# A change to a kernel

A Trainium2 kernel in Tile. Each change is traced through the code before it is run; then its result is given, and at the end why.

## The inputs

From the reference program:

~~~python
D_MODEL = 1024
BATCH = 1
SEQ = 512
DEPTH = 1
N_ATTN_HEADS = 8
HEAD_DIM = 64
ATTN_WIDTH = N_ATTN_HEADS * HEAD_DIM
DILATED_PATTERNS = ((128, 1), (512, 4), (2048, 16))
SPAN = 128
MAX_DILATION = 16
PAD_MULT = MAX_DILATION * SPAN
LRU_WIDTH = D_MODEL // 2
N_LRU_BLOCKS = 8
LRU_BLOCK = LRU_WIDTH // N_LRU_BLOCKS
CONV_WIDTH = 4
LRU_C = 8.0
MIX_WIDTH = ATTN_WIDTH + LRU_WIDTH
IN_WIDTH = 3 * ATTN_WIDTH + 2 * LRU_WIDTH
D_FF = 4 * D_MODEL
NORM_EPS = 1e-6
D_MIX = D_MODEL
GLA_WIDTH = D_MIX // 2
S5_WIDTH = D_MIX - GLA_WIDTH
GLA_HEADS = 4
GLA_DV = GLA_WIDTH // GLA_HEADS
GLA_DK = GLA_DV // 2
GLA_LOWRANK = 16
GLA_TAU = 16.0
GLA_CHUNK = 64
S5_CH = 16
S5_GROUPS = S5_WIDTH // S5_CH
S5_STATE = 64
DT_MIN = 1e-3
DT_MAX = 1e-1
N_EXPERTS = 32
TOP_K = 4
D_FF_2 = D_MODEL
SWIGLU_ALPHA = 1.702
SWIGLU_LIMIT = 7.0
MOE_BLOCK = 128
EPS = 1e-6
Q_COLS = GLA_HEADS * GLA_DK
K_COLS = GLA_HEADS * GLA_DK
V_COLS = GLA_WIDTH
G_COLS = GLA_WIDTH
A_COLS = GLA_LOWRANK
def setup_inputs(seed=0):
    out = dict(first_inputs(seed))
    for name, value in second_inputs(seed + 1).items():
        if name != "x":
            out[name + "_2"] = value
    return out
def setup_inputs(seed=0):
    import zlib
    import numpy as np
    out = dict(_drawn_inputs(seed))
    spreads = {}
    factors = {'b_rgate': 8.0,
     'b_igate': 4.831,
     'ffn_post_g_2': 5.256,
     'gla_norm_g_2': 3.123,
     's5_lambda_re_2': 8.0,
     's5_log_dt_2': 3.152,
     's5_b_re_2': 2.979,
     's5_b_im_2': 3.029,
     's5_c_re_2': 3.108,
     's5_c_im_2': 3.003,
     's5_glu_b_2': 8.0,
     'router_b_2': 3.352,
     'exp_b_gu_2': 8.0,
     'exp_b_down_2': 8.0}
    for name, (base, spread) in spreads.items():
        noise = np.random.default_rng([zlib.crc32(name.encode()), seed]).standard_normal(out[name].shape)
        drawn = base * np.exp(spread * noise) if base else spread * noise
        out[name] = __import__('jax').numpy.asarray(drawn.astype(out[name].dtype))
    for name, factor in factors.items():
        out[name] = (out[name] * factor).astype(out[name].dtype)
    return out
~~~

## The kernel

This version passes the check below. Parts that the changes do not touch are left out, as marked.

~~~python
import math
from contextlib import ExitStack
import concourse.bass as bass
import concourse.tile as tile
from concourse import mybir
from concourse.masks import make_identity
F32 = mybir.dt.float32
F32R = mybir.dt.float32r
BF16 = mybir.dt.bfloat16
I32 = mybir.dt.int32
U32 = mybir.dt.uint32
AF = mybir.ActivationFunctionType
# ... lines 13 to 17 left out
P = 128
D = 1024
T = 512
NT = T // P
KD = D // P
# ... lines 23 to 33 left out
    g.ps = ent(name="ps", bufs=2, space=PSUM)
# ... lines 35 to 43 left out
    return g.ps.tile([P, 512], F32, tag="mm", bufs=4, name=name)
def tr_tile(g, name):
    return g.ps.tile([P, 512], F32, tag="tr", bufs=2, name=name)
def sm_tile(g, name):
    return g.ps.tile([P, 512], F32, tag="sm", bufs=2, name=name)
def uid(g, s):
    g.n += 1
    return f"{s}_{g.n}"
# ... lines 52 to 77 left out
    for _ in first:
        for x in others:
            next(x, None)
def behind(g, after, before):
    g.tc.add_manual_dep(after.ins, before.name, mybir.DependencyInfo(mybir.DependencyClass.NoSync, mybir.DependencyReason.DATA), reason="in turn")
# ... lines 83 to 160 left out
    ps = mm_tile(g, name)
# ... lines 162 to 166 left out
class Head:
    def __init__(self, g, hT, wsrcs, name):
        self.g, self.hT, self.name, self.ps = g, hT, name, []
        self.n = [w.shape[-1] for w in wsrcs]
        self.src = [w.rearrange("(k p) n -> p k n", p=P) for w in wsrcs]
# ... lines 172 to 175 left out
    def fetch(self):
        j = len(self.st)
        if j < 4:
            self.st.append(fetch_w(self.g, self.src[j], KD, self.n[j]))
    def first(self):
# ... lines 181 to 188 left out
    def second(self):
        for j in range(4):
            ch_part(self.g, self.hT, self.w[j], self.ps[j], self.n[j], slice(256, 512))
            yield
def paced(gen, n):
    for _ in gen:
        for _ in range(n):
            yield
def lin_tok(g, aT, W, KT, done, tails=(2, 8), order=None, head=None, pace=1):
    order = order or range(KT)
    for nh in range(2):
        pss = [mm_tile(g, uid(g, "plt")) for _ in range(NT)]
        held = []
        for n, k in enumerate(order):
            if k % 2 == 0:
                src = W[k * P:(k + 2) * P, nh * 512:(nh + 1) * 512]
# ... lines 205 to 228 left out
        for i in range(NT):
# ... lines 230 to 234 left out
            if i == 1:
                after = paced(rests(2, 3), pace)
            abreast(chains[i - 1], chains[i], after)
            if i == 2:
                finished(after)
                after = head.gens[0] if head else iter(())
# ... lines 241 to 247 left out
def lin_v(g, hT, wsrc, v, tick=lambda: None):
    nc = g.nc
    for c in range(2):
        pss = [mm_tile(g, uid(g, "pv")) for i in range(2)]
        wp = []
        for kh in range(2):
            src = wsrc[kh * 512:(kh + 1) * 512, c * 256:(c + 1) * 256]
            wp.append(load_w(g, src.rearrange("(k p) n -> p k n", p=P), 4, 256))
        for i in range(NT):
            o = pss[i // 2][:, (i % 2) * 256:(i % 2 + 1) * 256]
            cs = slice(i * P, (i + 1) * P)
# ... lines 259 to 264 left out
class PostNorm:
    def __init__(self, g, pool, xsrc, gb, then, tag="m0", bufs=1, more=None):
        self.g, self.gb, self.xsrc, self.then, self.more = g, gb, xsrc, then, more
# ... lines 268 to 270 left out
    def fetch(self, i):
        if i < NT:
            pool = self.more if self.more and i >= 2 else self.g.xp
            self.xt[i] = pool.tile([P, D], F32, tag="xt", bufs=2, name=uid(self.g, "xt"))
            self.g.nc.sync.dma_start(self.xt[i], self.xsrc[i * P:(i + 1) * P, :])
# ... lines 276 to 285 left out
    def second(self, i, ps):
        g = self.g
        nc = g.nc
        ss, v = small(g, 1, "ps"), small(g, 1, "pv")
        square_sum(g, ps, ss)
        t = g.xp.tile([P, 512], F32, tag="t", bufs=1, name=uid(g, "t"))
        nc.vector.tensor_tensor(out=t, in0=ps, in1=self.gb[:, 512:], op=ALU.mult)
        yield
        nc.vector.scalar_tensor_tensor(out=v, in0=ss, scalar=1.0 / D, in1=self.v0[:, i:i + 1], op0=ALU.mult, op1=ALU.add)
        yield
        r = yield from rsqrt_steps(g, v, g.xp)
        xt = self.xt.pop(i)
        nc.vector.scalar_tensor_tensor(out=xt[:, :512], in0=self.m0[:, i, :], scalar=r, in1=xt[:, :512], op0=ALU.mult, op1=ALU.add)
        yield
        self.last = nc.vector.scalar_tensor_tensor(out=xt[:, 512:], in0=t, scalar=r, in1=xt[:, 512:], op0=ALU.mult, op1=ALU.add).ins
        yield
        yield from self.then(i, xt)
        if not self.more:
            self.fetch(i + 2)
def params(g):
# ... lines 306 to 318 left out
    pr = g.cst.tile([n, P], F32, name="pr")
# ... lines 320 to 322 left out
    for name, src, k in rows:
# ... lines 324 to 379 left out
def lru(g, pool, lin, rec):
# ... lines 381 to 383 left out
    for t, nm in ((wr, "w_rgate"), (wi, "w_igate")):
        nc.gpsimd.memset(t, 0.0)
        src = a[nm][0].rearrange("(t h) c d -> h c t d", h=2)
# ... lines 387 to 390 left out
    for m in range(4):
        xr = pool.tile([P, T + 3], F32, tag="xr", bufs=1, name=f"xr{m}")
        nc.gpsimd.memset(xr[:, 0:3], 0.0)
        ps = lin(12 + m, f"pxr{m}")
# ... lines 395 to 401 left out
        ps = lin(16 + m, f"pgr{m}")
# ... lines 403 to 405 left out
        pr, pi = mm_tile(g, f"pgr_{m}"), mm_tile(g, f"pgi_{m}")
# ... lines 407 to 409 left out
        nc.scalar.activation(tr, pr, AF.Tanh, bias=g.col["hb_r"][:, m:m + 1], scale=0.5)
        nc.scalar.activation(ti, pi, AF.Tanh, bias=g.col["hb_i"][:, m:m + 1], scale=0.5)
# ... lines 412 to 434 left out
def block1_mixer(g, ctx, x_out, hT, fill):
# ... lines 436 to 438 left out
    with tc.tile_pool(name="px", bufs=NT) as px:
# ... lines 440 to 470 left out
    def ahead():
        if len(sts) < len(order):
            sts.append(fetch_ch(g, tile_of(order[len(sts)])))
# ... lines 474 to 496 left out
        ps = mm_tile(g, uid(g, "psc"))
# ... lines 498 to 537 left out
        for _ in f:
            pass
    def aT(k, nh):
# ... lines 541 to 550 left out
def block1_mlp(g, ctx, x_in, hT, gpost, then, fill, first, head):
# ... lines 552 to 560 left out
    def aT(k, nh):
# ... lines 562 to 568 left out
        ps = first[m] if m < 4 else lin_ch(g, hT, w1[:, m * P:(m + 1) * P], f"pf{m}")
# ... lines 570 to 587 left out
def ada(g, pool, fin, rs, space=None):
# ... lines 589 to 604 left out
    quarters = lambda x: x.rearrange("(q n) -> q n", q=4)
# ... lines 606 to 613 left out
    def fetch():
        if len(sts) < len(todo):
            r, k = todo[len(sts)]
            sts.append(pool.tile([P, D], F32, tag="adaw", bufs=4, name=uid(g, "ada_w")) if space is None else space[len(sts) % 4])
            nc.sync.dma_start(sts[-1], a["ada_w_2"][0, k * P:(k + 1) * P, r * D:(r + 1) * D])
    for _ in range(ADA_N if space is None else ADA_M):
# ... lines 620 to 636 left out
ADA_R = 3
# ... lines 638 to 644 left out
def s5_prep(g, pool, s5d, blank):
    pend, n = [], 0
    for _ in s5_steps(g, pool, s5d, blank, lambda dst, src: pend.append((n, dst, src))):
        n += 1
        while pend and pend[0][0] + 2 < n:
            _, dst, src = pend.pop(0)
# ... lines 651 to 653 left out
    for _, dst, src in pend:
        g.nc.sync.dma_start(dst, src)
def s5_steps(g, pool, s5d, blank, later):
# ... lines 657 to 659 left out
    V, Q = nc.vector, nc.gpsimd
    zero = pool.tile([P, 1, P], F32, bufs=1, name="s5zero")
    Q.memset(zero, 0.0)
    for q in range(4):
        nc.gpsimd.dma_start(s5d[q, :, OFF["g1"]:OFF["g1"] + 1024].rearrange("p (g c) -> p g c", c=P), zero.to_broadcast([P, QG, P]))
    for dst in blank:
        n = dst.shape[0] // 32
        later(dst.rearrange("(p r) (h n) -> p (r h) n", p=P, n=P), zero.to_broadcast([P, n, P]))
# ... lines 668 to 682 left out
    V.tensor_tensor(out=th, in0=li, in1=dt, op=ALU.mult)
    V.tensor_tensor(out=t, in0=lr, in1=dt, op=ALU.mult)
# ... lines 685 to 687 left out
    V.scalar_tensor_tensor(out=r, in0=kf, scalar=-6.28125, in1=th, op0=ALU.mult, op1=ALU.add)
    V.scalar_tensor_tensor(out=r, in0=kf, scalar=-0.0019350051879882812, in1=r, op0=ALU.mult, op1=ALU.add)
    V.scalar_tensor_tensor(out=r, in0=kf, scalar=-3.0199159819567e-07, in1=r, op0=ALU.mult, op1=ALU.add)
    V.tensor_scalar(r, r, 3.1415925, -3.1415925, op0=ALU.min, op1=ALU.max)
    sn, cs = sm("sn"), sm("cs")
    nc.scalar.activation(sn, r, AF.Sin)
    V.scalar_tensor_tensor(out=t, in0=r, scalar=-1.0, in1=r, op0=ALU.mult, op1=ALU.max)
    V.tensor_scalar(t, t, -1.0, math.pi / 2, op0=ALU.mult, op1=ALU.add)
    nc.scalar.activation(cs, t, AF.Sin)
# ... lines 697 to 699 left out
    V.tensor_tensor(out=ar, in0=mag, in1=cs, op=ALU.mult)
    V.tensor_tensor(out=ai, in0=mag, in1=sn, op=ALU.mult)
# ... lines 702 to 705 left out
        V.tensor_tensor(out=t, in0=xr, in1=ar, op=ALU.mult)
        V.tensor_tensor(out=u, in0=xi, in1=ai, op=ALU.mult)
        V.tensor_tensor(out=pw[0][:, :, p], in0=t, in1=u, op=ALU.subtract)
        V.tensor_tensor(out=t, in0=xr, in1=ai, op=ALU.mult)
        V.tensor_tensor(out=u, in0=xi, in1=ar, op=ALU.mult)
        V.tensor_tensor(out=pw[1][:, :, p], in0=t, in1=u, op=ALU.add)
    yield
    fr, fi, den, x = sm("fr"), sm("fi"), sm("den"), sm("x")
    V.tensor_tensor(out=t, in0=lr, in1=lr, op=ALU.mult)
    V.tensor_tensor(out=u, in0=li, in1=li, op=ALU.mult)
    V.tensor_tensor(out=den, in0=t, in1=u, op=ALU.add)
    V.reciprocal(den, den)
    V.tensor_scalar(x, ar, -1.0, None, op0=ALU.add)
    V.tensor_tensor(out=t, in0=x, in1=lr, op=ALU.mult)
    V.tensor_tensor(out=u, in0=ai, in1=li, op=ALU.mult)
    V.tensor_tensor(out=t, in0=t, in1=u, op=ALU.add)
    V.tensor_tensor(out=fr, in0=t, in1=den, op=ALU.mult)
    V.tensor_tensor(out=t, in0=ai, in1=lr, op=ALU.mult)
    V.tensor_tensor(out=u, in0=x, in1=li, op=ALU.mult)
    V.tensor_tensor(out=t, in0=t, in1=u, op=ALU.subtract)
    V.tensor_tensor(out=fi, in0=t, in1=den, op=ALU.mult)
    ph = []
    pc, ps_ = cs, sn
# ... lines 729 to 734 left out
        V.tensor_tensor(out=t, in0=pc, in1=pc, op=ALU.mult)
        V.tensor_tensor(out=u, in0=ps_, in1=ps_, op=ALU.mult)
        V.tensor_tensor(out=nc_, in0=t, in1=u, op=ALU.subtract)
        V.scalar_tensor_tensor(out=ns_, in0=pc, scalar=2.0, in1=ps_, op0=ALU.mult, op1=ALU.mult)
        V.tensor_tensor(out=t, in0=nc_, in1=nc_, op=ALU.mult)
        V.tensor_tensor(out=u, in0=ns_, in1=ns_, op=ALU.mult)
        V.tensor_tensor(out=t, in0=t, in1=u, op=ALU.add)
        V.tensor_scalar(t, t, -0.5, 1.5, op0=ALU.mult, op1=ALU.add)
        V.tensor_tensor(out=nc_, in0=nc_, in1=t, op=ALU.mult)
        V.tensor_tensor(out=ns_, in0=ns_, in1=t, op=ALU.mult)
        pc, ps_ = nc_, ns_
    m8 = sm("m8")
    V.tensor_tensor(out=m8, in0=mag, in1=mag, op=ALU.mult)
    V.tensor_tensor(out=m8, in0=m8, in1=m8, op=ALU.mult)
    V.tensor_tensor(out=m8, in0=m8, in1=m8, op=ALU.mult)
# ... lines 750 to 763 left out
    bc = lambda v: v.unsqueeze(2).to_broadcast([P, G, S5H])
# ... lines 765 to 771 left out
    for q in range(4):
# ... lines 773 to 776 left out
        gs = slice(q * QG, (q + 1) * QG)
        v0 = pt[:, 0:P].rearrange("p (g h) -> p g h", h=S5H)
        v1 = pt[:, P:2 * P].rearrange("p (g h) -> p g h", h=S5H)
        nc.scalar.copy(csd[0:64, gs], v0[0:64])
# ... lines 781 to 789 left out
    Q.tensor_tensor(out=dd, in0=g.ident[:S5H, :S5H].unsqueeze(1).to_broadcast([S5H, G, S5H]), in1=dc.unsqueeze(2).to_broadcast([S5H, G, S5H]), op=ALU.mult)
# ... lines 791 to 793 left out
    def til(tag, name):
        return g.xp.tile([P, D], F32, tag=tag, name=name).rearrange("p (a b c) -> p a b c", b=8, c=S5H)
    for q in range(4):
        gs = slice(q * QG, (q + 1) * QG)
        pb = lambda t_, o, gs=gs: t_[:, gs, o:o + 8].unsqueeze(3).to_broadcast(sh)
        hb = lambda t_, gs=gs: t_[:, gs, :].unsqueeze(2).to_broadcast(sh)
# ... lines 800 to 805 left out
        V.tensor_tensor(out=w3b, in0=pb(pw[0], 1), in1=hb(cxd), op=ALU.mult)
        V.tensor_tensor(out=tmd, in0=pb(pw[1], 1), in1=hb(csd), op=ALU.mult)
        V.tensor_tensor(out=w3b, in0=w3b, in1=tmd, op=ALU.subtract)
# ... lines 809 to 816 left out
        cst_ = g.xp.tile([P, D], F32, tag="xn", name=f"s5tab{q}").rearrange("p (c a b) -> p c a b", c=2, a=QG)
        x12 = pool.tile([P, 2, QG, 32], F32, tag="s5v", bufs=1, name=f"s5x{q}")
        ct, st_, x1, x2 = cst_[:, 0], cst_[:, 1], x12[:, 0], x12[:, 1]
        Q.memset(ct[:, :, 0:1], 1.0)
        Q.memset(st_[:, :, 0:1], 0.0)
        for lvl in range(6):
            m = 1 << lvl
            b = lambda v, gs=gs, m=m: v[:, gs].unsqueeze(2).to_broadcast([P, QG, m])
            c0, s0, c1, s1 = ct[:, :, 0:m], st_[:, :, 0:m], ct[:, :, m:2 * m], st_[:, :, m:2 * m]
            y1, y2 = x1[:, :, 0:m], x2[:, :, 0:m]
# ... lines 827 to 837 left out
        for h in range(2):
            w2 = pool.tile([P, 4, 192], F32, tag="s5w2", bufs=2, name=f"s5w2_{q}_{h}")
# ... lines 840 to 842 left out
            pv = pt.rearrange("p (k c) -> p k c", c=P)
            nc.scalar.copy(w2[:, :, 0:P], pv)
            nc.scalar.mul(w2[:, :, P:192], pv[:, :, 0:64], -1.0)
# ... lines 846 to 848 left out
        for h in range(2):
# ... lines 850 to 855 left out
            nc.scalar.copy(kv.rearrange("p g a b -> p (g a b)"), pk[:S5H, :])
# ... lines 857 to 863 left out
        Q.tensor_copy(rho[:, :, 1:64], m8[:, gs].unsqueeze(2).to_broadcast([P, QG, 63]))
        later(o("rho", 512), rho.rearrange("p a b -> p (a b)"))
        yield
def s5_quads(g, cp, sp, us, s5d, yT):
    nc = g.nc
    yd = g.dr.tile([4, P, QG, 64], F32, name="yd")
    def consts(q, half):
        t = sp.tile([P, 3072], F32, tag="s5" + "ab"[half], bufs=1, name=f"s5{'ab'[half]}{q}")
        nc.gpsimd.dma_start(t, s5d[q, :, half * 3072:(half + 1) * 3072])
# ... lines 873 to 875 left out
    for q in range(4):
# ... lines 877 to 881 left out
        for k in range(QG):
            c = slice(k * 64, (k + 1) * 64)
            nc.tensor.matmul(p1[:, c], w2[:, k, 0:P], u[:, k, :], start=True, stop=True)
            nc.tensor.matmul(p2[:, c], w2[:, k, 64:192], u[:, k, :], start=True, stop=True)
        t1, t2 = e("f0"), e("f1")
        nc.vector.tensor_tensor(out=t1, in0=p1, in1=co, op=ALU.mult)
        nc.vector.tensor_tensor(out=t2, in0=p2, in1=si, op=ALU.mult)
        nc.vector.tensor_tensor(out=t1, in0=t1, in1=t2, op=ALU.add)
        nc.vector.tensor_tensor_scan(out=t2, data0=rho, data1=t1, initial=0.0, op0=ALU.mult, op1=ALU.add)
        s1, s2 = (cp.tile([P, QG, 64], F32, tag=x, name=f"{x}_{q}") for x in ("f2", "f3"))
# ... lines 892 to 898 left out
        py = tr_tile(g, f"py{q}")
        for k in range(QG):
            c = slice(k * 64, (k + 1) * 64)
# ... lines 902 to 912 left out
def decays(g, cp, ps_of, eb, en, ee):
# ... lines 914 to 919 left out
    for m in range(2):
        ps = ps_of(m)
        x, ax = e("f0"), e("f1")
        nc.scalar.activation(x, ps, AF.Identity, bias=g.col["b_alpha"][:, m:m + 1])
# ... lines 924 to 926 left out
    for x, ax in xs:
        nc.scalar.activation(ax, ax, AF.Ln, bias=1.0)
    for m, (x, ax) in enumerate(xs):
# ... lines 930 to 933 left out
        nc.vector.tensor_tensor(out=ax.rearrange("p (c t) -> p c t", t=64), in0=bv[:, :, 63:64].to_broadcast([P, 8, 64]), in1=bv, op=ALU.subtract)
# ... lines 935 to 937 left out
def gla(g, cp, gp, qd, ki, ke, v, eb):
# ... lines 939 to 944 left out
    mu = mi.rearrange("p a b c -> p (a b c)").bitcast(U32)
    S = gp.tile([P, 8, 2, P], F32, bufs=1, name="S")
    nc.gpsimd.memset(S[:, 0], 0.0)
    for i in range(NT):
        tok = slice(i * P, (i + 1) * P)
        sT = gp.tile([P, 2, 256], F32, tag="sT", name=f"sT{i}")
        nc.gpsimd.memset(sT, 0.0)
        for b in range(2):
            ps = sm_tile(g, f"pgs{i}_{b}")
# ... lines 954 to 960 left out
        nc.scalar.copy(kt, pt[:, :256])
# ... lines 962 to 981 left out
        for b in range(2):
            po = mm_tile(g, f"pgo{i}_{b}")
            for m in range(2):
                h = m * 2 + b
                oc = slice(m * P, (m + 1) * P)
# ... lines 987 to 1006 left out
def block2_mixer(g, ctx, x_in, hT, fin, s5d, then, first):
# ... lines 1008 to 1014 left out
    yT = cp.tile([P, 4, T], F32, bufs=1, name="yT")
# ... lines 1016 to 1020 left out
    ps = first[0]
    al = cp.tile([16, T], F32, bufs=1, name="al")
    nc.scalar.copy(al, ps[:16])
    us = []
    for m in range(4):
        ps = first[m + 1] if m < 3 else lin(1552 + m * P, P, f"pu{m}")
        ut = sp.tile([P, 8, 64], F32, tag="ut", name=f"ut{m}")
        nc.scalar.copy(ut, ps.rearrange("p (n j) -> p j n", j=8))
# ... lines 1029 to 1035 left out
        ps = sm_tile(g, f"pla{m}")
        nc.tensor.matmul(ps, wal[:, m * P:(m + 1) * P], al, start=True, stop=True)
        return ps
    eb, en, ee = (cp.tile([P, 2, T], F32, bufs=1, name=x) for x in ("eb", "en", "ee"))
    decays(g, cp, logits, eb, en, ee)
    s5 = s5_quads(g, cp, sp, us, s5d, yT)
    qd = cp.tile([P, 2, T], F32, bufs=1, name="qd")
    for m in range(2):
        ps = lin(m * P, P, f"pq2_{m}")
# ... lines 1045 to 1047 left out
        ps = lin(256 + m * P, P, f"pk2_{m}")
# ... lines 1049 to 1053 left out
    for _ in s5:
# ... lines 1055 to 1058 left out
    sg = cp.tile([P, 4, T], F32, bufs=1, name="sg")
    for m in range(4):
        ps = lin(1024 + m * P, P, f"pog{m}")
        t = e("f0")
        nc.scalar.activation(t, ps, AF.Tanh, scale=0.5)
        nc.vector.scalar_tensor_tensor(out=sg[:, m, :], in0=t, scalar=1.0, in1=ps, op0=ALU.add, op1=ALU.mult)
        for _ in range(3):
            next(at)
    mix = pair_tile(g, "mix")
    def gated(i):
        tok = slice(i * P, (i + 1) * P)
# ... lines 1070 to 1078 left out
    yh, yl = (gp.tile([P, 4, T], F32R, bufs=1, name=f"y{x}") for x in "hl")
    for m in range(4):
        split(g, yh[:, m, :], yl[:, m, :], yT[:, m, :])
    for m in range(4):
        wh, wl = load_w(g, a["s5_glu_w_2"][0][:, m * P:(m + 1) * P].rearrange("(k p) n -> p k n", p=P), 4, P)
        ps = mm_tile(g, f"pglu{m}")
# ... lines 1085 to 1087 left out
        nc.scalar.activation(t, ps, AF.Tanh, scale=0.25, bias=g.col["hglu_b"][:, m:m + 1])
# ... lines 1089 to 1094 left out
        for _ in range(2):
# ... lines 1096 to 1098 left out
    for _ in at:
        pass
    gated(3)
    gpost = load_gain(g, fin[2, :], "g_mixpost2")
    cc.close()
    g.moe.tables(ctx, fin)
    pn = g.moe.pn = PostNorm(g, mp, x_in, gpost, then, "v2", 1, g.moe.rp)
    lin_tok(g, lambda k, nh: (mix[0][:, k, :], mix[1][:, k, :]), a["w_out_2"][0], 8, pn, order=(4, 5, 6, 7, 0, 1, 2, 3), head=g.moe.ahead, pace=PACE)
# ... lines 1107 to 1113 stand in the diff
PACE = 2
FILLS = 8
COUNTS = 4
class Moe:
    def __init__(self, g, ctx, hn, acc, spill):
        self.g, self.ctx, self.hn, self.acc, self.spill = g, ctx, hn, acc, spill
    def tables(self, ctx, fin):
# ... lines 1121 to 1123 left out
        self.rp = ctx.enter_context(tc.tile_pool(name="route", bufs=1))
        self.rr = ctx.enter_context(tc.tile_pool(name="rr", bufs=NT))
        t = lambda sh, name, dt=F32: pool.tile(sh, dt, name=name)
        s = lambda sh, name, dt=F32: self.rp.tile(sh, dt, name=name)
        iota = lambda o, pat, base, mul=0: nc.gpsimd.iota(o, pattern=pat, base=base, channel_multiplier=mul, allow_small_or_imprecise_dtypes=True)
        self.rw, self.rb = s([P, KD, NE], "rw"), s([P, NE], "rb")
        nc.scalar.dma_start(self.rw, a["router_w_2"][0].rearrange("(k p) e -> p k e", p=P))
        nc.scalar.dma_start(self.rb, a["router_b_2"][0].partition_broadcast(P))
        self.rows = s([2 * KD, P], "rows")
        for j in range(2):
            nc.scalar.dma_start(self.rows[j * KD:(j + 1) * KD, :], fin[3 + j, :].rearrange("(k p) -> k p", p=P))
# ... lines 1135 to 1137 left out
        self.pos = s([P, T], "pos")
        iota(self.pos, [[1, T]], 0)
        self.tok = s([P, NT], "tok")
        iota(self.tok, [[P, NT]], 1, 1)
        self.part, self.empty = {}, {}
        for n in (2, 4):
            self.part[n], self.empty[n] = s([P, 1], f"part{n}"), s([P, 1], f"empty{n}")
            w = P // n
            for h in range(n):
                nc.gpsimd.memset(self.part[n][h * w:(h + 1) * w], float(h - n))
                iota(self.empty[n][h * w:(h + 1) * w], [[0, 1]], T + 1, 1)
# ... lines 1149 to 1156 stand in the diff
        self.cols = t([P, 2 * KD], "cols")
        self.slots = []
        self.ring(self.ctx, RING[0], side="right")
        self.order()
    def ring(self, ctx, n, **kw):
        pool = ctx.enter_context(self.g.tc.tile_pool(name=f"ring{n}", bufs=1, reuse_waits="tile", **kw))
        self.slots += [(pool, f"w{j}") for j in range(n)]
    def token_tile(self, i, xt):
        g = self.g
        nc, V = g.nc, g.nc.vector
        hs = [slice(0, 512), slice(512, 1024)]
        xn = g.xp.tile([P, D], F32, tag="xn", name=uid(g, "xn"))
        tmp = lambda sh, name, dt=F32, bufs=2: self.rp.tile(sh, dt, tag=name, bufs=bufs, name=f"{name}{i}")
        ss, v = small(g, 2, "ss"), small(g, 2, "sv")
        hT = tmp([P, KD, P], "rT")
        square_sum(g, xt[:, hs[0]], ss[:, 0:1])
        for c in range(2):
# ... lines 1174 to 1177 left out
            nc.scalar.copy(hT[:, c * 4:c * 4 + 4, :].rearrange("p k t -> p (k t)"), pt)
        square_sum(g, xt[:, hs[1]], ss[:, 1:2])
        yield
        ps = sm_tile(g, f"plg{i}")
        for k in range(KD):
            nc.tensor.matmul(ps[:, :NE], hT[:, k, :], self.rw[:, k, :], start=(k == 0), stop=(k == KD - 1))
        V.tensor_scalar(v[:, 0:1], ss[:, 0:1], 1.0 / D, EPS, op0=ALU.mult, op1=ALU.add)
        yield
        V.scalar_tensor_tensor(out=v[:, 1:2], in0=ss[:, 1:2], scalar=1.0 / D, in1=v[:, 0:1], op0=ALU.mult, op1=ALU.add)
# ... lines 1187 to 1191 left out
        lg = tmp([P, NE], "lg")
        d = V.scalar_tensor_tensor(out=lg, in0=ps[:, :NE], scalar=r, in1=self.rb, op0=ALU.mult, op1=ALU.add)
        yield
        mx, ix = tmp([P, 8], "mx"), tmp([P, 8], "ix", U32)
        V.max(out=mx, in_=lg)
        yield
        V.max_index(out=ix, in_max=mx, in_values=lg)
# ... lines 1199 to 1202 left out
        oh, op = tmp([P, TOPK, NE], "oh"), tmp([P, TOPK, NE], "op")
        spread = lambda x: x.unsqueeze(2).to_broadcast([P, TOPK, NE])
        V.tensor_tensor(out=oh, in0=self.pos[:, :NE].unsqueeze(1).to_broadcast([P, TOPK, NE]), in1=spread(ixf), op=ALU.is_equal)
        yield
        V.tensor_reduce(out=self.M[:, i, :], in_=oh.rearrange("p k e -> p e k"), axis=AX.X, op=ALU.add)
        yield
        pp = ps[:, NE:2 * NE]
# ... lines 1210 to 1216 left out
        V.tensor_tensor(out=op, in0=oh, in1=pp.unsqueeze(1).to_broadcast([P, TOPK, NE]), op=ALU.mult)
        yield
        V.tensor_reduce(out=self.dst[:, i, :], in_=op, axis=AX.X, op=ALU.add)
        yield
        ew = self.ew[:, i]
        V.tensor_scalar(ew[:, :, 0:NE], oh, self.tok[:, i:i + 1], None, op0=ALU.mult)
        V.reciprocal(gs, gs)
        yield
        V.tensor_scalar(gt, gt, gs, None, op0=ALU.mult)
# ... lines 1226 to 1229 left out
        V.tensor_tensor(out=lo, in0=gt, in1=hi.bitcast(F32), op=ALU.subtract)
        V.tensor_tensor(out=ew[:, :, NE:2 * NE], in0=oh, in1=spread(hi.bitcast(F32)), op=ALU.mult)
        yield
        V.tensor_tensor(out=ew[:, :, 2 * NE:], in0=oh, in1=spread(lo), op=ALU.mult)
        yield
        if i == 0:
            self.ptab = [mm_tile(g, f"ptab{h}") for h in range(2)]
        self.place(0, i)
        yield
    def place(self, half, i):
        g = self.g
        eq = self.rp.tile([P, TOPK, 256], F32R, tag="eq", bufs=2, name=uid(g, "eq"))
        for k in range(TOPK):
            g.nc.vector.tensor_scalar(eq[:, k, :], self.pos[:, half * 256:half * 256 + 256], self.dst[:, i, k:k + 1], None, op0=ALU.is_equal)
            g.nc.tensor.matmul(self.ptab[half][:3 * NE, :256], self.ew[:, i, k, :], eq[:, k, :], start=(i == 0 and k == 0), stop=(i == NT - 1 and k == TOPK - 1))
# ... lines 1245 to 1260 stand in the diff
        nc.scalar.copy(self.gate[n][:, cs], pv[:, :, 1, :])
        V.tensor_tensor(out=self.gate[n][:, cs], in0=pv[:, :, 2, :], in1=self.gate[n][:, cs], op=ALU.add)
        return r.ins
    def route(self):
        g = self.g
        pc = sm_tile(g, "pcnt")
        for i in range(NT):
            g.nc.tensor.matmul(pc[0:1, :NE], self.ones[:, 0:1], self.M[:, i, :], start=(i == 0), stop=(i == NT - 1))
# ... lines 1269 to 1271 left out
        g.nc.vector.tensor_copy(self.cnt, pc[0:1, :NE])
        with g.tc.issue_after(r):
            self.table(4, 0)
            self.place(1, NT - 1)
            self.table(2, 1)
    def buffers(self, ctx):
        self.pool = ctx.enter_context(self.g.tc.tile_pool(name="moe2", bufs=1, reuse_waits="tile"))
# ... lines 1279 to 1284 stand in the diff
        self.ring(ctx, RING[1] - 1)
        self.slots.insert(RING[0] + LATE, late)
        self.fills = []
        for _ in range(RING[1]):
            self.load(1)
            self.fills.append(self.last)
    def fetch(self, x, e, c):
        self.g.nc.gpsimd.indirect_dma_start(out=x, out_offset=None, in_=self.hn, in_offset=bass.IndirectOffsetOnAxis(ap=self.idx[2][:, c, e:e + 1], axis=0))
        return x
    def transposed(self, x, xT, scale=None, pt=None, after=None):
        g = self.g
        pt = mm_tile(g, uid(g, "ptx")) if pt is None else pt
        for b in range(4):
            d = g.nc.tensor.transpose(pt[:, b * P:(b + 1) * P], x[:, b * P:(b + 1) * P], g.ident)
            if after is not None:
                behind(g, d, after)
        if scale is not None:
            g.nc.scalar.mul(xT.rearrange("p b s -> p (b s)"), pt, scale)
            return
        out, src = (x.rearrange("p b (h s) -> p b h s", h=2) for x in (xT, pt.rearrange("p (b s) -> p b s", b=4)))
        col = lambda j: self.cols[:, j * KD:(j + 1) * KD].rearrange("p (h b) -> p b h", h=2).unsqueeze(3).to_broadcast([P, 4, 2, 64])
        g.nc.vector.tensor_tensor(out=out, in0=src, in1=col(1), op=ALU.mult)
        g.nc.vector.tensor_tensor(out=out, in0=out, in1=col(0), op=ALU.add)
    def first_chunk(self, x, tag, scale=None, after=None):
        xT = self.pool.tile([P, 4, P], F32, tag=tag, bufs=1, name=uid(self.g, tag))
        self.transposed(x, xT, scale, tr_tile(self.g, uid(self.g, "ptx")), after)
        return xT
    def swiglu(self, act, pg, pu, n):
        nc = self.g.nc
        gm, th = (self.pool.tile([P, 512], F32, tag="y", bufs=2, name=uid(self.g, x))[:, :n] for x in ("gm", "th"))
        act = act[:, :n]
        nc.vector.tensor_scalar(gm, pg, 7.0, None, op0=ALU.min)
        nc.scalar.activation(th, gm, AF.Tanh, scale=0.851)
# ... lines 1318 to 1324 stand in the diff
        w, N = P // n, D // n
        if n == 2:
            pg, pu = mm_tile(g, uid(g, "pg")), mm_tile(g, uid(g, "pu"))
            nc.tensor.matmul(pg, self.sel[e], self.bias[:, 0, :], start=True, stop=False)
# ... lines 1329 to 1347 stand in the diff
        W = self.W["dn", e]
        w, N = P // n, D // n
        nb = N // P
        py = sm_tile(g, uid(g, "py"))[:, :N]
# ... lines 1352 to 1357 stand in the diff
            lhs = aT[:, k % nb, (k // nb) * w:(k // nb + 1) * w]
            for h in range(n):
                o = (k % 2) * D + h * N
                nc.tensor.matmul(py[h * w:(h + 1) * w, :], lhs, W[k // 2][:, o:o + N], start=False, stop=(k == KD - 1))
            if k == 4 and mid is not None:
                mid()
        y = self.pool.tile([P, 512], F32, tag="y", bufs=2, name=uid(g, "y"))[:, :N]
        nc.scalar.mul(y, py, self.gate[n][:, c, e:e + 1])
        acc = self.acc if n == 2 else self.acc.rearrange("r (h n) -> (r h) n", h=2)
        nc.gpsimd.indirect_dma_start(out=acc, out_offset=bass.IndirectOffsetOnAxis(ap=self.idx[n][:, c, e:e + 1], axis=0), in_=y, in_offset=None, compute_op=ALU.add)
    def load(self, n, limit=True):
        g = self.g
        for _ in range(n):
# ... lines 1371 to 1377 left out
            else:
                src = g.a["exp_w_down_2"][0, e, k * 2 * P:(k + 1) * 2 * P, :]
                d = g.nc.sync.dma_start(w.rearrange("p (k n) -> p k n", k=2), src.rearrange("(k p) n -> p k n", p=P))
            self.turn(d.ins, limit)
            self.W.setdefault((kind, e), []).append(w)
# ... lines 1383 to 1387 left out
    def slot(self, j, name):
        pool, tag = self.slots[(len(self.flight) + j) % sum(RING)]
        return pool.tile([P, 2, D], F32, tag=tag, name=uid(self.g, name))
    def select(self, e):
        s = self.sel[e] = self.pool.tile([P, P], F32R, tag="sel", bufs=2, name=uid(self.g, "sel"))
        one = self.pick[:, :, e].unsqueeze(2)
        self.g.nc.vector.tensor_copy(s.rearrange("p (h s) -> p h s", h=2), one.to_broadcast([P, 2, 64]))
        self.g.nc.vector.tensor_copy(self.sel4[e % 2][:, 32:160].rearrange("p (h s) -> p h s", h=2)[:, :, 0:32], one.to_broadcast([P, 2, 32]))
    def quarters(self, e, odd):
        return self.sel4[e % 2][:, 0:P] if odd else self.sel4[e % 2][:, 32:32 + P]
    def begin(self, e):
        g = self.g
        if e % COUNTS == 0:
            engines = (ET.PE, ET.DVE, ET.Activation, ET.Pool, ET.SP)
            loads, vals = g.nc.values_load_multi_w_load_instructions(self.cnt[0:1, e:e + COUNTS], engines=engines, min_val=0, max_val=T)
            for l in loads:
                if l.ins.engine == ET.SP:
                    behind(g, l, self.fills[FILLS + e // COUNTS])
# ... lines 1406 to 1423 stand in the diff
        label = uid(self.g, name)
        self.g.tc.mark_branch_hint_location(label, hint=self.r[e] > n, engines=[ET.PE])
# ... lines 1426 to 1482 stand in the diff
        dn = lambda e: [("dn", e, k) for k in range(KD // 2)]
        self.seq = iter(gu(0) + [x for e in range(NE) for x in (gu(e + 1) if e + 1 < NE else []) + dn(e)])
    def ahead(self):
        g = self.g
        nc, a = g.nc, g.a
        ps = sm_tile(g, "prt")
        cols, rc = self.cols, self.rp.tile([1, NE], F32, name="rc")
        nc.tensor.transpose(ps[:, :2 * KD], self.rows, g.ident[:2 * KD, :2 * KD])
        nc.scalar.copy(cols, ps[:, :2 * KD])
        for k in range(KD):
            nc.tensor.matmul(ps[0:1, P:P + NE], cols[:, k:k + 1], self.rw[:, k, :], start=(k == 0), stop=(k == KD - 1))
        nc.scalar.copy(rc, ps[0:1, P:P + NE])
        nc.tensor.matmul(ps[:, 2 * P:2 * P + NE], self.ones[0:1, :], rc, start=True, stop=True)
        nc.vector.tensor_tensor(out=self.rb, in0=ps[:, 2 * P:2 * P + NE], in1=self.rb, op=ALU.add)
        nc.vector.tensor_tensor(out=self.rw, in0=self.rw, in1=cols[:, KD:].unsqueeze(2).to_broadcast([P, KD, NE]), op=ALU.mult)
        gu = a["exp_b_gu_2"][0].rearrange("e (j h n) -> h e j n", j=2, n=512)
        dn = a["exp_b_down_2"][0].rearrange("e (h n) -> h e n", n=512)
        for j in range(3):
            if j != 1:
                raws = self.rp.tile([P, TOPK, 256], F32R, tag="eq", bufs=2, name=f"braw{j}").bitcast(F32).rearrange("p k s -> p (k s)")
            raw = raws[:, j % 2 * 512:(j % 2 + 1) * 512]
            for p0 in range(0, P, 32):
                h = p0 // 32 % 2
                nc.sync.dma_start(raw[p0:p0 + 32], gu[h, :, j] if j < 2 else dn[h])
            b = self.bias[:, j]
            nc.scalar.copy(b, raw)
            nc.gpsimd.tensor_tensor(out=b[64:128], in0=raw[64:128], in1=b[64:128].bitcast(F32), op=ALU.subtract)
        nc.gpsimd.tensor_tensor(out=self.pick.rearrange("p h e -> p (h e)"), in0=g.ident[:, 0:64], in1=g.ident[:, 64:128], op=ALU.add)
        before = g.last
        for _ in range(RING[0]):
            self.load(1, False)
            g.tc.add_manual_dep(self.last, before.name, mybir.DependencyInfo(mybir.DependencyClass.NoSync, mybir.DependencyReason.DATA), reason="in turn")
    def run(self):
        self.sel, self.r, self.x = {}, {}, {}
# ... lines 1517 to 1524 stand in the diff
            if e < NE:
# ... lines 1526 to 1537 stand in the diff
                aT = self.first_chunk(acts[0], "aT", 0.5, after=blk)
                prev = acts
            if e + 1 < NE:
                self.select(e + 1)
def finish(g, x3, fin, out):
    nc, moe = g.nc, g.moe
    g.xp = moe.last_pool
    rows = [s[:, j, :] for s in [moe.slot(j, "fin") for j in range(5)] for j in range(2)]
    gb, g.junk, res, fs = rows[8], rows[9][:, :512], rows[0:NT], rows[NT:2 * NT]
    for dst, src in ((gb, fin[5, :].partition_broadcast(P)), *((res[i], x3[i * P:(i + 1) * P, :]) for i in range(NT))):
        moe.turn(nc.sync.dma_start(dst, src).ins)
    def chain(i):
# ... lines 1550 to 1554 left out
        hs = [slice(0, 512), slice(512, 1024)]
# ... lines 1556 to 1563 left out
    cs = [chain(i) for i in range(NT)]
    for c in cs:
        next(c)
    live = []
    while cs or live:
        if cs:
            live.append(cs.pop(0))
        for _ in range(4):
            live = [c for c in live if next(c, MARK) is not MARK]
def tile_kernel(tc, a, out):
    with ExitStack() as ctx:
# ... lines 1575 to 1579 left out
        x1 = g.dr.tile([T, D], F32, name="x1")
        x2 = g.dr.tile([T, D], F32, name="x2")
        x3 = g.dr.tile([T, D], F32, name="x3")
        fin = g.dr.tile([6, D], F32, name="fin")
# ... lines 1584 to 1586 left out
        spill = g.dr.tile([2, NCH - 2, P, 512], F32, name="spill")
# ... lines 1588 to 1598 left out
        with ExitStack() as c1:
            first = block1_mixer(g, c1, x1, hT, lambda pool: ada(g, pool, fin, range(ADA_R)))
        gpost = load_gain(g, a["mlp_norm_post"], "g_mlppost")
        with ExitStack() as c1:
            first = block1_mlp(g, c1, x1, hT, gpost, then1, lambda pool, space: (s5_prep(g, pool, s5d, (acc, hn[1024:1152, :])), ada(g, pool, fin, range(ADA_R, 6), space)), first, lambda: block2_head(g, hT))
        with ExitStack() as c1:
            g.moe = Moe(g, cm, hn, acc, spill)
            block2_mixer(g, c1, x2, hT, fin, s5d, then2, first)
# ... lines 1607 to 1621 left out
def kernel(**inputs):
# ... lines 1623 to 1631 left out
    out = nc.dram_tensor("out_0", (T, D), F32, kind="ExternalOutput").ap()
# ... lines 1633 to 1635 left out
    return r.results[0]["out_0"].reshape(1, T, D)
~~~

## The check

Each version is built for the chip and then run in the instruction-level simulator with its race detector on. The run must end, and the outputs must be finite and agree with the reference within bounds. A version can fail by a data race, a semaphore race, a deadlock, NaN or inf, wrong values, a read of memory that it has not written, or a refusal by the build. The simulator fills memory that was never written with NaN and refuses most reads of bytes that still belong to an earlier tile. Tile gives a tile its slot at its first write; tiles of one tag take their slots in the order in which the code first writes them, while other ready work may be reordered; a deadlock over slots is found when the kernel is built. The race detector takes semaphore waits and drains, with what follows from them, as order. Queue order serves between TensorE's matmuls and transposes, except in the row-tile case below; on another engine it does not order a compute instruction's write after an earlier compute instruction's read, whatever the distance. It also counts as data races, when nothing orders them, two engines on one PSUM bank and 32-partition quadrant, reads included; two matmuls from different row tiles of one tiling mode into one bank and quadrant; and two Pool instructions in which different Q7 cores both read or both write the same 16 partitions, the cores being counted from each operand's start partition. A wait on an engine's compute instruction covers its earlier compute instructions. Most reads of SBUF or PSUM bytes last written under another tensor's name are refused, padding included.

## Change 1, to the kernel above

~~~diff
--- before.py
+++ after.py
@@ -1107,7 +1107,7 @@
 NE, TOPK = 32, 4
 CH = 64
 NCH = T // CH
-HALF_CH = 4
+QUARTERS = 2
 RING = 5, 16
 FLIGHT = 2
 LATE = 9
@@ -1149,8 +1149,8 @@
         self.M = s([P, NT, NE], "M")
         self.dst = s([P, NT, TOPK], "dst")
         self.ew = s([P, NT, TOPK, 3 * NE], "ew", F32R)
-        self.idx = {2: t([P, NCH, NE], "idx2", U32), 4: t([P, HALF_CH, NE], "idx4", U32)}
-        self.gate = {2: t([P, NCH, NE], "gate2"), 4: t([P, HALF_CH, NE], "gate4")}
+        self.idx = {2: t([P, NCH, NE], "idx2", U32), 4: t([P, QUARTERS, NE], "idx4", U32)}
+        self.gate = {2: t([P, NCH, NE], "gate2"), 4: t([P, QUARTERS, NE], "gate4")}
         self.cnt = t([1, NE], "cnt", I32)
         self.bias = t([P, 3, 512], "bias", F32R)
         self.pick = t([P, 2, NE], "pick", F32R)
@@ -1245,16 +1245,17 @@
     def table(self, n, half):
         g = self.g
         nc, V = g.nc, g.nc.vector
-        w = P // n
-        d = self.rp.tile([3 * NE, 4, n, w], F32, tag="dup", bufs=2, name=uid(g, "dup"))
-        src = self.ptab[half][:3 * NE, :256].rearrange("p (c s) -> p c s", s=CH)[:, :, 0:w]
-        (nc.scalar.copy if n == 2 else V.tensor_copy)(d, src.unsqueeze(2).to_broadcast([3 * NE, 4, n, w]))
+        w, m = P // n, 4 if n == 2 else QUARTERS
+        d = self.rp.tile([3 * NE, 4, 2, CH], F32, tag="dup", bufs=2, name=uid(g, "dup")).rearrange("p c h s -> p (c h s)")[:, :m * P].rearrange("p (c h s) -> p c h s", h=n, s=w)
+        first = 0 if n == 2 else CH
+        src = self.ptab[half][:3 * NE, first:first + m * w].rearrange("p (c s) -> p c s", s=w)
+        (nc.scalar.copy if n == 2 else V.tensor_copy)(d, src.unsqueeze(2).to_broadcast([3 * NE, m, n, w]))
         pr = tr_tile(g, uid(g, "ptab"))
-        for c in range(4):
+        for c in range(m):
             nc.tensor.transpose(pr[:, c * 96:(c + 1) * 96], d[:, c].rearrange("p h s -> p (h s)"), g.ident[:96, :96])
-        pv = pr[:, :384].rearrange("p (c j e) -> p c j e", j=3, e=NE)
-        cs = slice(half * 4, half * 4 + 4)
-        e = self.rp.tile([P, 4, NE], F32, tag="emp", bufs=2, name=uid(g, "emp"))
+        pv = pr[:, :m * 96].rearrange("p (c j e) -> p c j e", j=3, e=NE)
+        cs = slice(half * 4, half * 4 + m)
+        e = self.rp.tile([P, 4, NE], F32, tag="emp", bufs=2, name=uid(g, "emp"))[:, :m]
         V.tensor_scalar(e, pv[:, :, 0, :], 0.0, self.empty[n], op0=ALU.is_equal, op1=ALU.mult)
         V.tensor_tensor(out=e, in0=pv[:, :, 0, :], in1=e, op=ALU.add)
         r = V.tensor_scalar(self.idx[n][:, cs], e, float(n), self.part[n], op0=ALU.mult, op1=ALU.add)
@@ -1279,6 +1280,8 @@
         self.sel4 = [self.pool.tile([P, 160], F32R, name=f"sel4{j}") for j in range(2)]
         for s in self.sel4:
             self.g.nc.gpsimd.memset(s.bitcast(F32), 0.0)
+        for x in (self.act(1), self.act(1), self.xrows(1)):
+            self.g.nc.gpsimd.memset(x, 0.0)
         self.last_pool = ctx.enter_context(self.g.tc.tile_pool(name="fin", bufs=NT))
         self.ring(ctx, 1)
         late = self.slots.pop()
@@ -1318,7 +1321,7 @@
         nc.vector.tensor_scalar(act, pu, 7.0, -7.0, op0=ALU.min, op1=ALU.max)
         nc.vector.scalar_tensor_tensor(out=act, in0=act, scalar=1.0, in1=gm, op0=ALU.add, op1=ALU.mult)
         nc.vector.scalar_tensor_tensor(out=act, in0=th, scalar=1.0, in1=act, op0=ALU.add, op1=ALU.mult)
-    def up(self, n, e, xT, act, mid=None):
+    def up(self, n, e, xT, act, q=0, mid=None):
         g = self.g
         nc = g.nc
         W = self.W["gu", e]
@@ -1329,19 +1332,23 @@
             nc.tensor.matmul(pu, self.sel[e], self.bias[:, 1, :], start=True, stop=False)
         else:
             ps = mm_tile(g, uid(g, "pgu"))
-            pg, pu = ps[:, 0:N], ps[:, N:2 * N]
+            both = ps.rearrange("p (j n) -> p j n", j=2)
+            pg, pu = both[:, 0, :], both[:, 1, :]
             for odd in range(2):
-                nc.tensor.matmul(ps.rearrange("p (j n) -> p j n", j=2), self.quarters(e, odd), self.bias[:, 0:2, odd * N:(odd + 1) * N], start=not odd, stop=False)
+                nc.tensor.matmul(both, self.quarters(e, odd), self.bias[:, 0:2, odd * N:(odd + 1) * N], start=not odd, stop=False)
         for k in range(KD):
-            lhs = xT[:, k % 4, (k // 4) * 64:(k // 4) * 64 + w]
-            for o, ps in ((0, pg), (D, pu)):
+            lhs = xT[:, k % 4, (k // 4) * 64 + q * w:(k // 4) * 64 + (q + 1) * w]
+            if n == 2:
+                for o, ps in ((0, pg), (D, pu)):
+                    for h in range(n):
+                        nc.tensor.matmul(ps[h * w:(h + 1) * w, :], lhs, W[k][:, o + h * N:o + (h + 1) * N], start=False, stop=(k == KD - 1))
+            else:
+                wk = W[k].rearrange("p (j h n) -> p h j n", j=2, h=n)
                 for h in range(n):
-                    nc.tensor.matmul(ps[h * w:(h + 1) * w, :], lhs, W[k][:, o + h * N:o + (h + 1) * N], start=False, stop=(k == KD - 1 and (n == 2 or o > 0)))
+                    nc.tensor.matmul(both[h * w:(h + 1) * w], lhs, wk[:, h], start=False, stop=(k == KD - 1))
             if k == 4 and mid is not None:
                 mid()
         self.swiglu(act, pg, pu, N)
-        if n == 4:
-            nc.gpsimd.memset(act[:, N:], 0.0)
     def down(self, n, e, c, aT, mid=None):
         g = self.g
         nc = g.nc
@@ -1352,6 +1359,7 @@
         if n == 2:
             nc.tensor.matmul(py, self.sel[e], self.bias[:, 2, :], start=True, stop=False)
         else:
+            aT = aT[:, c * nb:(c + 1) * nb]
             for odd in range(2):
                 nc.tensor.matmul(py, self.quarters(e, odd), self.bias[:, 2, odd * N:(odd + 1) * N], start=not odd, stop=False)
         for k in range(KD):
@@ -1406,18 +1414,16 @@
             self.r.update(zip(range(e, e + COUNTS), vals))
         if e:
             self.first(e)
-        with g.tc.If(self.r[e] > CH):
-            self.fetch(self.x[e][1], e, 1)
     def first(self, e):
-        x = [self.pool.tile([P, 512], F32, tag=f"xg{c}", bufs=1, name=uid(self.g, "xg")) for c in range(2)]
-        self.x[e] = self.fetch(x[0], e, 0), x[1]
-    def either(self, r, c, f):
-        if c >= HALF_CH:
-            return f(2)
-        with self.g.tc.If(r > c * CH + CH // 2) as cmp:
-            f(2)
-        with cmp.Else():
-            f(4)
+        self.x[e] = self.fetch(self.xrows(0), e, 0)
+    def second(self, e):
+        x = self.x1 = self.xrows(1)
+        with self.g.tc.If(self.r[e] > CH):
+            self.fetch(x, e, 1)
+    def xrows(self, c):
+        return self.pool.tile([P, 512], F32, tag=f"xg{c}", bufs=1, name=uid(self.g, "xg"))
+    def act(self, c):
+        return self.pool.tile([P, 512], F32, tag=f"act{c}", bufs=1 + c, name=uid(self.g, "act"))
     def late(self):
         return [self.pool.tile([P, 512], F32, tag=f"late{c}", bufs=1, name=uid(self.g, "late")) for c in range(2)]
     def hinted(self, e, n, name):
@@ -1426,57 +1432,55 @@
         return label
     def tile_up(self, e, xT):
         g, tc, r = self.g, self.g.tc, self.r[e]
-        act = lambda c, bufs: self.pool.tile([P, 512], F32, tag=f"act{c}", bufs=bufs, name=uid(g, "act"))
-        act0, act1 = act(0, 1), act(1, 2)
-        x1 = self.x.pop(e)[1]
+        act0, act1 = self.act(0), self.act(1)
+        x1 = self.x1
+        t1 = self.turned(1)
         more = self.hinted(e, CH, "up")
-        self.up(2, e, xT, act0)
+        self.up(2, e, xT, act0, mid=lambda: self.transposed(x1, t1))
+        def chunk(c, more):
+            with tc.If(r > c * CH, label=more):
+                more = self.hinted(e, (c + 1) * CH, "up") if c + 1 < NCH else None
+                t, a = self.turned(2), x[c % 2]
+                self.transposed(a, t)
+                if more:
+                    self.fetch(x[(c + 1) % 2], e, c + 1)
+                self.up(2, e, t, a)
+                g.nc.gpsimd.dma_start(self.spill[e % 2, c - 2], a)
+                if more:
+                    chunk(c + 1, more)
         with tc.If(r > CH, label=more):
-            x, t = self.late(), self.turned()
-            with tc.If(r > CH + CH // 2):
+            more = self.hinted(e, CH + CH // 2, "up")
+            self.up(4, e, t1, act1[:, 0:256], 0)
+            with tc.If(r > CH + CH // 2, label=more):
+                x = self.late()
                 self.fetch(x[0], e, 2)
-            def ahead(c):
-                if c < NCH:
-                    self.transposed(x1 if c == 1 else x[c % 2], t[c % 2])
-            more = self.hinted(e, 2 * CH, "up")
-            ahead(1)
-            self.either(r, 1, lambda n: self.up(n, e, t[1], act1, (lambda: ahead(2)) if n == 2 else None))
-            with tc.If(r > 2 * CH, label=more):
-                for c in range(2, NCH):
-                    with tc.If(r > c * CH):
-                        a = x[c % 2]
-                        if c + 1 < NCH:
-                            self.fetch(x[(c + 1) % 2], e, c + 1)
-                        self.either(r, c, lambda n: self.up(n, e, t[c % 2], a, (lambda: ahead(c + 1)) if n == 2 else None))
-                        g.nc.gpsimd.dma_start(self.spill[e % 2, c - 2], a)
+                more = self.hinted(e, 2 * CH, "up")
+                self.up(4, e, t1, act1[:, 256:512], 1)
+                chunk(2, more)
         return act0, act1
-    def tile_down(self, e, aT, act1):
+    def tile_down(self, e, aT, act1, more):
         g, tc, r = self.g, self.g.tc, self.r[e]
         back = lambda a, c: g.nc.gpsimd.dma_start(a, self.spill[e % 2, c - 2])
-        more = self.hinted(e, CH, "down")
-        self.down(2, e, 0, aT)
+        t1 = self.turned(1)
+        self.down(2, e, 0, aT, mid=lambda: self.transposed(act1, t1, 0.5))
+        def chunk(c, more):
+            with tc.If(r > c * CH, label=more):
+                more = self.hinted(e, (c + 1) * CH, "down") if c + 1 < NCH else None
+                t, a = self.turned(2), self.late()[c % 2]
+                back(a, c)
+                self.transposed(a, t, 0.5)
+                self.down(2, e, c, t)
+                if more:
+                    chunk(c + 1, more)
         with tc.If(r > CH, label=more):
-            a, t = self.late(), self.turned()
-            with tc.If(r > 2 * CH):
-                back(a[0], 2)
-            def ahead(c):
-                self.transposed(act1 if c == 1 else a[c % 2], t[c % 2], 0.5)
-            more = self.hinted(e, 2 * CH, "down")
-            ahead(1)
-            self.either(r, 1, lambda n: self.down(n, e, 1, t[1]))
-            with tc.If(r > 2 * CH, label=more):
-                ahead(2)
-                for c in range(2, NCH):
-                    with tc.If(r > c * CH):
-                        if c + 1 < NCH:
-                            with tc.If(r > (c + 1) * CH):
-                                back(a[(c + 1) % 2], c + 1)
-                        self.either(r, c, lambda n: self.down(n, e, c, t[c % 2]))
-                        if c + 1 < NCH:
-                            with tc.If(r > (c + 1) * CH):
-                                ahead(c + 1)
-    def turned(self):
-        return [self.pool.tile([P, 4, P], F32, tag="T1", bufs=2, name=uid(self.g, "T1")) for _ in range(2)]
+            more = self.hinted(e, CH + CH // 2, "down")
+            self.down(4, e, 0, t1)
+            with tc.If(r > CH + CH // 2, label=more):
+                more = self.hinted(e, 2 * CH, "down")
+                self.down(4, e, 1, t1)
+                chunk(2, more)
+    def turned(self, c):
+        return self.pool.tile([P, 4, P], F32, tag=f"T{c}", bufs=1, name=uid(self.g, "T1"))
     def order(self):
         self.W, self.flight = {}, []
         gu = lambda e: [("gu", e, k) for k in range(KD)]
@@ -1517,8 +1521,9 @@
         block = lambda: self.g.nc.cur_bb.bb.instructions[-1]
         self.select(0)
         self.first(0)
-        xT = self.first_chunk(self.x[0][0], "xT")
+        xT = self.first_chunk(self.x[0], "xT")
         self.begin(0)
+        self.second(0)
         self.begin(1)
         prev = None
         for e in range(NE + 1):
@@ -1526,12 +1531,16 @@
                 acts = self.tile_up(e, xT)
                 blk = block()
                 self.load(KD)
+            if e:
+                more = self.hinted(e - 1, CH, "down")
             if e + 1 < NE:
-                xT = self.first_chunk(self.x[e + 1][0], "xT", after=blk)
+                xT = self.first_chunk(self.x[e + 1], "xT", after=blk)
             if e + 2 < NE:
                 self.begin(e + 2)
+            if e + 1 < NE:
+                self.second(e + 1)
             if prev is not None:
-                self.tile_down(e - 1, aT, prev[1])
+                self.tile_down(e - 1, aT, prev[1], more)
                 blk = block()
                 self.load(KD // 2)
             if e < NE:
~~~

### Trace

1. The diff, hunk by hunk.
- `HALF_CH = 4` becomes `QUARTERS = 2`; `idx4` and `gate4` shrink to [P, 2, NE].
- `table`: `m` is 4 or 2 chunks, source columns start at `first`, and `dup` and `emp` are cut views of full tiles.
- `buffers`: memsets of two `act1` tiles and one `xg1` tile.
- `up`: parameter `q`, PSUM view `both`, one matmul per `h` for n = 4, and the memset of `act[:, N:]` is removed.
- `down`: `aT` is cut to `c * nb:(c + 1) * nb` for n = 4.
- `begin`, `first`, `second`: the fetch into `xg1` moves to `second`; `either` is removed.
- `tile_up`, `tile_down`: transposes of `x1` and `act1` run unconditionally through `mid`, chunk 1 becomes two quarters, later chunks are nested `If` blocks.
- `turned(c)`: tags `T1` and `T2`, `bufs=1` each.
- `run`: `second(0)`, `second(e + 1)`, and the "down" hint moves earlier.

2. `table`. For n = 2: w = 64, m = 4, the view is [96, 4, 2, 64], columns 0:256, as before. For n = 4: w = 32, m = 2, 256 of 512 columns, source columns 64:128, so c = 0 holds positions 64 to 95 and c = 1 holds 96 to 127. `pr` uses 192 columns. The printed call is `self.table(4, 0)`, giving `cs = slice(0, 2)`, which fits [P, 2, NE]. Every column of `d` that is read was written by the copy. `down(4, e, 0)` and `down(4, e, 1)` read `idx[4][:, 0]` and `idx[4][:, 1]`, matching these quarters.

3. `up` with n = 4. N = 256. `lhs` columns for q = 0 are 0:32 (k < 4) and 64:96; for q = 1 they are 32:64 and 96:128. These are slots 0 to 31 and 32 to 63 of each feature half of `t1`. `wk` splits 2048 columns as j = 2, h = 4, n = 256, so `wk[:, h]` is gate columns `h*256` and up columns `D + h*256`, the old `o + h * N`. The output `both[h*32:(h+1)*32]` is 512 columns, one bank, one quadrant, starting at 0, 32, 64 or 96. Only the first bias matmul has `start=True`; it covers all 128 partitions and all 512 columns, and the rest accumulate. All matmuls contract from partition 0, so no row tiles meet. Shapes and flags agree.

4. `down` with n = 4. nb = 2. `act1[:, 0:256]` transposes to blocks 0 and 1 of `t1`, `act1[:, 256:512]` to blocks 2 and 3, and c = 0, 1 selects them. Each quarter reads only the blocks its own `up` produced; the scale 0.5 is kept.

5. Space. The old `T1` had two slots of 2 KiB; `T1` and `T2` now have one each. The four-way tables shrink. Nothing grows.

6. Slot order of `T1` and PSUM. The writes go `tile_up(0)`, `tile_up(1)`, `tile_down(0)`, `tile_up(2)`. Each `t1` is last read inside the `If` of the same function, before the next `t1` is written. In `tile_up`, `pg`, `pu` and the `pt` of `mid` hold three of the four `mm` slots. No cycle arises there. `xg1`: `second(e + 1)` follows `tile_up(e)`, which holds the last read of the previous `x1`, so one slot suffices. `act1` has two slots, and tile e is read in `tile_down(e)` after `tile_up(e + 1)`: two live tiles, two slots.

7. The new unconditional read of `x1`. `second` allocates `x = self.x1 = self.xrows(1)` with a fresh name from `uid(self.g, "xg")`. Its only writer is `self.fetch(x, e, 1)` under `If(self.r[e] > CH)`. The reader is `self.up(2, e, xT, act0, mid=lambda: self.transposed(x1, t1))`, which stands before `with tc.If(r > CH, label=more)`. At k = 4 it issues four `nc.tensor.transpose` instructions over `x1[:, b*P:(b+1)*P]` for every expert. In the old code this read was `ahead(1)`, inside `If(r > CH)`. Who writes these bytes under this name when `r[e] <= 64`? Nobody. The memset in `buffers` writes another tile, `self.xrows(1)` with its own uid. For e = 0 the slot holds that tile's zeros; for later e it holds the rows of an earlier expert's tile, or still the zeros. The check refuses most reads of bytes last written under another tensor's name, so the memset makes the bytes finite but may not make the read legal.

8. Does an expert with at most 64 tokens occur? The counts sum to T × TOPK = 512 × 4 = 2048 over 32 experts, a mean of exactly 64. Not all counts can exceed their mean, so at least one expert has `r <= 64` for any input. The router bias scaled by 3.352 skews the load further, which leaves many experts under 64. At the first such expert e, the fetch in `second(e)` is skipped and the transposes in `tile_up(e)` read the stale slot. This does not depend on the schedule.

9. The same pattern on `act1`. `act1 = self.act(1)` is a fresh tile per expert, written only by `swiglu` inside the `If` blocks. `tile_down` now runs `self.transposed(act1, t1, 0.5)` over all 512 columns outside any `If`. With `r <= 64` no byte was written under that name. With 64 < r <= 96 only columns 0:256 were, and the old `memset(act[:, N:], 0.0)` that covered the rest is gone. So only with r > 96 is the whole tile written under its own name. If expert 0 has a count between 65 and 96, this read in `tile_down(0)` can come first; it is the same kind of read.

10. Nested chunks. In `tile_up`, `x[0]` is fetched for chunk 2 under r > 96; chunk c fetches c + 1 into the other tile before it is read. `up(2, e, t, a)` overwrites `a` after its transposes, an order Tile tracks on the tile. In `tile_down`, `self.late()[c % 2]` creates two tiles and uses one; the other is never written and so takes no slot. `back(a, c)` writes all of `a` before the transpose. `T2` is written and read within one chunk before the nested chunk writes the next.

11. Build risks. The memset tiles have no reader, the "down" hint is marked ahead of the `If` in `second`, and `If` blocks nest up to eight deep. The Trainium skill does not say how the builder treats these. The end of `hinted` and the body of `buffers` before the ring are left out, so nothing printed shows a refusal.

12. Weighing. The arithmetic of the quarter path holds, and the stale transposes feed nothing when the `If` is skipped, so values would be right if the reads were allowed. The read of `x1` in step 7 and of `act1` in step 9 touch bytes belonging to an earlier tile, and step 8 makes at least one such expert certain. A build refusal from step 11 is only possible. The forecast is a refused read of another tile's data in an early expert's `mid` transposes.

Verdict before the run: it reads memory that it has not written, or goes out of bounds (chance of passing: 17 in 100).

### Result

The version failed with a data race.

~~~text
RaceCondition: Single-core race (core 0)
READ(xg_1127_8635) without proper synchronization with prior op WRITE(xg_1106_8534) which is Pool instruction #209, but this READ is only synchronized with Pool instructions through #206.
Prior Instruction I-8537 :  PL Memset out=[dt.float32@xg_1106_8534_set:[[512, 128], [1, 512]]] mode=Const constant=0  update:S[Pool_49]++1
Current Instruction I-8675 :  PE Matmult wait:S[DMASW2_49]>=160 out=[dt.float32@ptx_1135_8674_set:[[512, 128], [1, 128]]] in=[dt.float32@ident_75_set:[[128, 128], [1, 128]], dt.float32@xg_1127_8635_set:[[512, 128], [1, 128]]] start_tensor_calc=True stop_tensor_calc=True is_transpose=True tile_size=(128, 128) tile_position=(0, 0) 
~~~

## Why change 1 failed

Another version passed the same check. Against the failing version:

~~~diff
--- before.py
+++ after.py
@@ -1280,7 +1280,9 @@
         self.sel4 = [self.pool.tile([P, 160], F32R, name=f"sel4{j}") for j in range(2)]
         for s in self.sel4:
             self.g.nc.gpsimd.memset(s.bitcast(F32), 0.0)
-        for x in (self.act(1), self.act(1), self.xrows(1)):
+        tile = lambda name: self.pool.tile([P, 512], F32, name=name)
+        self.x1, self.act1 = tile("x1"), [tile(f"act1{j}") for j in range(2)]
+        for x in (self.x1, *self.act1):
             self.g.nc.gpsimd.memset(x, 0.0)
         self.last_pool = ctx.enter_context(self.g.tc.tile_pool(name="fin", bufs=NT))
         self.ring(ctx, 1)
@@ -1415,15 +1417,10 @@
         if e:
             self.first(e)
     def first(self, e):
-        self.x[e] = self.fetch(self.xrows(0), e, 0)
+        self.x[e] = self.fetch(self.pool.tile([P, 512], F32, tag="xg", bufs=1, name=uid(self.g, "xg")), e, 0)
     def second(self, e):
-        x = self.x1 = self.xrows(1)
         with self.g.tc.If(self.r[e] > CH):
-            self.fetch(x, e, 1)
-    def xrows(self, c):
-        return self.pool.tile([P, 512], F32, tag=f"xg{c}", bufs=1, name=uid(self.g, "xg"))
-    def act(self, c):
-        return self.pool.tile([P, 512], F32, tag=f"act{c}", bufs=1 + c, name=uid(self.g, "act"))
+            self.fetch(self.x1, e, 1)
     def late(self):
         return [self.pool.tile([P, 512], F32, tag=f"late{c}", bufs=1, name=uid(self.g, "late")) for c in range(2)]
     def hinted(self, e, n, name):
@@ -1432,7 +1429,7 @@
         return label
     def tile_up(self, e, xT):
         g, tc, r = self.g, self.g.tc, self.r[e]
-        act0, act1 = self.act(0), self.act(1)
+        act0, act1 = self.pool.tile([P, 512], F32, tag="act0", bufs=1, name=uid(g, "act")), self.act1[e % 2]
         x1 = self.x1
         t1 = self.turned(1)
         more = self.hinted(e, CH, "up")
~~~

The message pairs the memset of `self.xrows(1)` in `buffers` (`xg_1106`, I-8537, Pool #209) with the first transpose of `mid=lambda: self.transposed(x1, t1)` (I-8675), which reads `xg_1127`, likely the tile of `second(0)`. The two are different tiles in the single `xg1` slot, so Tile has no read-after-write edge between them. The only instruction that takes the slot over from the memset tile is `self.fetch(x, e, 1)`, under `If(self.r[e] > CH)`. Expert 0 likely had at most 64 tokens, so the fetch was skipped, and TensorE, ordered with Pool only through #206, read bytes that #209 writes. The rule comes from the message: a read on another engine needs proper synchronization with the last write of its bytes. In the kernel before the change the same read, `ahead(1)`, stood under the same condition as the fetch.

The repair allocates `tile("x1")` once, memsets it, and fetches into `self.x1`, so memset and read share a tile and are ordered on every path. This cures the missing order. The trace's second fault, the read of a fresh `act1`, is gone too: `self.act1[e % 2]` is persistent and memset.

By the code only the checker objects: outside `transposed` itself, `t1` is read only under `If(r > CH)`, so the raced bytes feed no output (not run on a chip).

The trace in hindsight. Step 7 found the right read and the right memset, then went wrong on order: "For e = 0 the slot holds that tile's zeros" and "the memset makes the bytes finite". It assumed the Pool memset had finished before the TensorE transposes, without asking which wait orders them. The printed code shows none: the memset tile has its own `uid`, no instruction reads it, and the first write of the next `xg1` tile sits inside the `If` of `second`. With that `If` skipped, the read is unordered with the last write of the slot, which is a data race as well as a read under another name. Step 11 noted "The memset tiles have no reader" but filed it as a build risk only, and step 6 closed `xg1` on slot count. Step 12 therefore weighed only the refused read and a possible build refusal, and no race. The counts in steps 2 to 4, 8 and 11 hold on recount. Step 11 is wrong that the end of `hinted` and the body of `buffers` before the ring are left out: the kernel above prints both.

To carry over. When a read moves out of an `If` while the first write of its tile stays inside, check the skipped path twice: under which name the slot was last written, and which wait orders the reader after that write. A memset on another tile of the same tag gives the reader neither the name nor the wait.
